# A change to a kernel

A Trainium2 kernel in Tile for eight cores. Each change is traced through the code before it is run; then its result is given, and at the end why.

## The inputs

From the reference program:

~~~python
D_MODEL = 1024
BATCH = 1
SEQ = 512
DEPTH = 2
GRID_W = 64
NA_WIN_ROWS = 8
NA_WIN_COLS = 16
NA_HEADS = 16
NA_HEAD_DIM = D_MODEL // NA_HEADS
MLA_HEADS = 16
MLA_Q_RANK = 384
MLA_KV_RANK = 256
MLA_NOPE = 64
MLA_ROPE = 32
MLA_V = 64
ROPE_BASE = 10000.0
Q_BLOCK = 128
PLE_DIM = 256
EPS = 1e-6
N_MIXERS = 2
N_A = (DEPTH + 1) // 2
N_B = DEPTH // 2
kernel_name = "hybrid_natten_mla_encoder"
_drawn_inputs = setup_float32
def setup_float32(seed: int = 0) -> dict:
    key = jax.random.key(0)
    ks = jax.random.split(key, 20)
    f32 = jnp.float32
    def w(k, shape, fan_in):
        return jax.random.normal(k, shape, f32) * fan_in ** -0.5
    def gain(k, shape):
        return 1.0 + 0.05 * jax.random.normal(k, shape, f32)
    na_in = 4 * NA_HEADS * NA_HEAD_DIM
    mla_in = MLA_Q_RANK + MLA_KV_RANK + MLA_ROPE + MLA_HEADS * MLA_V
    return {
        "x": jax.random.normal(ks[0], (BATCH, SEQ, D_MODEL), f32),
        "p": jax.random.normal(ks[1], (DEPTH, BATCH, SEQ, PLE_DIM), f32),
        "norm_g": gain(ks[2], (DEPTH, D_MODEL)),
        "na_w_in": w(ks[3], (N_A, D_MODEL, na_in), D_MODEL),
        "na_rpb": 0.1 * jax.random.normal(ks[4], (N_A, NA_HEADS, 2 * NA_WIN_ROWS - 1, 2 * NA_WIN_COLS - 1), f32),
        "na_w_out": w(ks[5], (N_A, NA_HEADS * NA_HEAD_DIM, D_MODEL), NA_HEADS * NA_HEAD_DIM),
        "mla_w_in": w(ks[6], (N_B, D_MODEL, mla_in), D_MODEL),
        "mla_q_norm": gain(ks[7], (N_B, MLA_Q_RANK)),
        "mla_w_qb": w(ks[8], (N_B, MLA_Q_RANK, MLA_HEADS * (MLA_NOPE + MLA_ROPE)), MLA_Q_RANK),
        "mla_kv_norm": gain(ks[9], (N_B, MLA_KV_RANK)),
        "mla_w_kvb": w(ks[10], (N_B, MLA_KV_RANK, MLA_HEADS * (MLA_NOPE + MLA_V)), MLA_KV_RANK),
        "mla_w_out": w(ks[11], (N_B, MLA_HEADS * MLA_V, D_MODEL), MLA_HEADS * MLA_V),
        "ple_norm": gain(ks[12], (DEPTH, D_MODEL)),
        "ple_w_gate": w(ks[13], (DEPTH, D_MODEL, D_MODEL), D_MODEL),
        "ple_w_proj": w(ks[14], (DEPTH, PLE_DIM, D_MODEL), PLE_DIM),
        "final_norm": gain(ks[15], (D_MODEL,)),
    }
def setup_float32(seed=0):
    import zlib
    import numpy as np
    out = dict(_drawn_inputs(seed))
    spreads = {}
    factors = {'norm_g': 6.554, 'na_rpb': 8.0, 'mla_q_norm': 8.0, 'mla_kv_norm': 8.0, 'ple_norm': 99.981}
    for name, (base, spread) in spreads.items():
        noise = np.random.default_rng([zlib.crc32(name.encode()), seed]).standard_normal(out[name].shape)
        drawn = base * np.exp(spread * noise) if base else spread * noise
        out[name] = __import__('jax').numpy.asarray(drawn.astype(out[name].dtype))
    for name, factor in factors.items():
        out[name] = (out[name] * factor).astype(out[name].dtype)
    return out
def setup_inputs():
    return {k: jnp.asarray(v).astype(jnp.bfloat16) for k, v in setup_float32(0).items()}
~~~

## The kernel

This version passes the check below.

~~~python
import numpy as np
from concourse.replica_groups import get_cc_xor_peer_info
from concourse import mybir
import concourse.bass as bass
BF = mybir.dt.bfloat16
F32 = mybir.dt.float32
F16 = mybir.dt.float16
F32R = mybir.dt.float32r
A = mybir.AluOpType
ACTF = mybir.ActivationFunctionType
AX = mybir.AxisListType
ET = mybir.EngineType
GROUPS = [list(range(8))]
EPS = 1e-6
SC = 96.0 ** -0.5
def input_shard_spec():
    c8 = ("core_a", "core_b", "hbm")
    return {
        "p": (None, None, c8, None),
        "na_rpb": (None, c8, None, None),
        "mla_w_qb": (None, None, c8),
        "mla_w_kvb": (None, None, c8),
    }
ALIAS = {
    "xall": "xT", "wo1": "wr", "wg1": "xw",
    "h1": "h0", "hp1": "hp", "th1": "gs", "t3": "t1", "x2": "hpg",
    "sz1": "zs", "z1t": "zth", "ph1": "rB", "ob": "th", "hg1": "hg",
    "q1_0": "qz0", "q1_1": "qz1", "k1_0": "kTp", "k1_1": "zf", "v1": "vTp", "go": "gz",
    "oall": "wcl", "kraw0": "dlo", "kraw1": "dhi", "D": "BM", "pj1": "wk4",
}
def _tables():
    import ml_dtypes
    bf = ml_dtypes.bfloat16
    ident = np.eye(128, dtype=np.float32)
    rev = ident[::-1].copy()
    mask = np.zeros((128, 3, 32), np.float32)
    for ti, b in enumerate((0, 1, 3)):
        for pr in range(128):
            col = 16 * b + 15 - pr % 16
            st = min(max(col - 8, 0), 48)
            for cc in range(32):
                kc = 16 * b - 8 + cc
                if not (st <= kc < st + 16):
                    mask[pr, ti, cc] = -1e9
    pos = np.arange(512, dtype=np.float32)
    inv = (1.0 / (10000.0 ** (np.arange(0, 32, 2, dtype=np.float32) / 32))).astype(np.float32)
    ang = pos[:, None] * inv[None, :]
    c, s = np.cos(ang).T, np.sin(ang).T
    cs = np.concatenate([c, c, -s, s], 0)
    cs = (np.concatenate([cs, cs], 0) / 16).astype(np.float16)
    bfc = np.concatenate([ident, rev, mask.reshape(128, 96)], 1).astype(bf)
    c32 = np.concatenate([c, c], 0)
    s32 = np.concatenate([-s, s], 0)
    csk = np.stack([np.tile(c32, (4, 1)), np.tile(s32, (4, 1))], 1).astype(np.float32)
    return bfc, cs, csk
def kernel(tc, ins, outs):
    nc = tc.nc
    bfc_np, cs_np, csk_np = _tables()
    bfc_d = nc.inline_tensor(bfc_np, name="bfc")
    cs_d = nc.inline_tensor(cs_np, name="csd")
    csk_d = nc.inline_tensor(csk_np, name="cskd")
    out = outs[0]
    sync, act, dve, pool, pe = nc.sync, nc.scalar, nc.vector, nc.gpsimd, nc.tensor
    def after(inst, dep):
        tc.add_manual_dep(inst.ins, dep.ins.name,
                          mybir.DependencyInfo(mybir.DependencyClass.Sync, mybir.DependencyReason.DATA), reason="gate")
    with tc.sbuf_pool(name="sb", bufs=1) as P, tc.psum_pool(name="ps", bufs=1) as PS, \
            tc.manual_schedule(engines={ET.PE, ET.DVE, ET.Activation, ET.Pool, ET.SP}):
        def T(shape, dt, name, bufs=1):
            return P.tile(shape, dt, name=name, tag=ALIAS.get(name, name), bufs=bufs)
        def ptile(tag, bufs):
            return lambda shape, name, dt=F32: PS.tile(shape, dt, name=name, tag=tag, bufs=bufs)
        mmps, tpps, sps, smps = ptile("mm", 2), ptile("tp", 2), ptile("s", 2), ptile("sm", 2)
        wz = T([128, 512], BF, "warm")
        dve.memset(wz[:], 0.0)
        one1 = T([1, 1], F32, "one1")
        dve.memset(one1[:], 1.0)
        rpT = T([128, 2, 249], BF, "rpT")
        dve.memset(rpT[:], 0.0)
        epst = T([128, 1], F32, "epst")
        dve.memset(epst[:], EPS)
        dum = T([1, 1], F32, "dum")
        mh = T([128, 1], F32, "mh")
        dve.memset(mh[:], -0.5)
        def table(func):
            act.activation(dum[:], one1[:], func)
        table(ACTF.Sqrt)
        def warm(n, ps=None, cols=512):
            if ps is None:
                ps = smps([128, 512], "fill")
            for _ in range(n):
                pe.matmul(ps[:, 0:cols], lhsT=wz[:, 0:128], rhs=wz[:, 0:cols], start=True, stop=True)
        x = ins["x"][0]
        bfc = T([128, 352], BF, "bfc")
        xw = T([128, 8192], BF, "xw")
        xt = [xw[:, 1024 * t:1024 * t + 1024] for t in range(4)]
        wb = [xw[:, 4096 + 1024 * j:5120 + 1024 * j].rearrange("p (k n) -> p k n", k=8) for j in range(4)]
        grow = T([37, 128], BF, "grow")
        sync.dma_start(out=xt[0], in_=x[0:128, :])
        sync.dma_start(out=bfc[:], in_=bfc_d[:, :])
        sync.dma_start(out=grow[0:16, :], in_=ins["norm_g"].rearrange("i (k p) -> (i k) p", p=128))
        for t in range(1, 4):
            sync.dma_start(out=xt[t], in_=x[128 * t:128 * t + 128, :])
        pid = sync.partition_id()
        w_in = ins["na_w_in"][0].rearrange("(k p) n -> p k n", p=128)
        rpb = ins["na_rpb"]
        def window(h, a, n, b, m, lo, hi):
            sync.dma_start(out=rpT[16 * a + b:16 * (a + n - 1) + b + m, h, lo:hi],
                           in_=bass.AP(rpb, 465 * h - 8 + 31 * a + b + lo, [[31, n], [1, m], [1, hi - lo]]))
        for j in range(4):
            for s in range(2):
                sync.dma_start(out=wb[j][:, 4 * s:4 * s + 4, :],
                               in_=w_in[:, 4 * s:4 * s + 4, bass.ds(pid * 128 + 1024 * j, 128)])
            if j == 1:
                window(0, 1, 7, 0, 16, 0, 249)
                window(1, 0, 7, 0, 16, 0, 249)
                window(0, 0, 1, 0, 8, 8, 249)
                window(0, 0, 1, 8, 8, 0, 249)
                window(1, 7, 1, 0, 8, 0, 249)
                window(1, 7, 1, 8, 8, 0, 241)
        xo = T([64, 1024], BF, "xo")
        sync.dma_start(out=xo[:], in_=x[bass.ds(pid * 64, 64), :])
        po = T([64, 2, 256], BF, "po")
        sync.dma_start(out=po[:], in_=ins["p"][:, 0].rearrange("i t c -> t i c"))
        sync.dma_start(out=grow[16:32, :], in_=ins["ple_norm"].rearrange("i (k p) -> (i k) p", p=128))
        sync.dma_start(out=grow[32:35, :], in_=ins["mla_q_norm"][0].rearrange("(k p) -> k p", p=128))
        sync.dma_start(out=grow[35:37, :], in_=ins["mla_kv_norm"][0].rearrange("(k p) -> k p", p=128))
        def loadw(src, kt, n, name, split, gate=None):
            t = T([128, kt, n], BF, name)
            v = src.rearrange("(k p) n -> p k n", p=128)
            st = kt // split
            for s in range(split):
                i = sync.dma_start(out=t[:, s * st:(s + 1) * st, :], in_=v[:, s * st:(s + 1) * st, :])
                if gate is not None and s == 0:
                    after(i, gate)
            return t
        w1v = ins["mla_w_in"][0].rearrange("(k p) n -> p k n", p=128)
        pj0 = loadw(ins["ple_w_proj"][0], 2, 1024, "pj0", 2)
        wkr = T([128, 8, 32], BF, "wkr")
        sync.dma_start(out=wkr[:], in_=w1v[:, :, 640:672])
        wo0 = loadw(ins["na_w_out"][0], 8, 1024, "wo0", 8)
        wg0 = T([128, 8, 1024], BF, "wg0")
        wg0v = ins["ple_w_gate"][0].rearrange("(k p) n -> p k n", p=128)
        NG = 4
        for s in range(NG):
            sync.dma_start(out=wg0[:, s, :], in_=wg0v[:, s, :])
        idb, rev = bfc[:, 0:128], bfc[:, 128:256]
        maskc = bfc[:, 256:352].rearrange("p (t c) -> p t c", t=3)
        warm(5)
        gps = smps([128, 16], "gps", BF)
        pe.transpose(gps[:], grow[0:16, :], idb[0:16, 0:16])
        gT0 = T([128, 16], F32, "gT0")
        dve.tensor_copy(gT0[:], gps[:])
        zf = T([128, 640], F32, "zf")
        qz = [T([128, 512], F32R, f"qz{h}") for h in range(2)]
        kTp = T([128, 8, 80], F32R, "kTp")
        vTp = T([128, 5, 8, 16], F16, "vTp")
        id16 = T([128, 128], F16, "id16")
        ones16 = T([128, 128], F16, "ones16")
        idf = T([128, 128], F32, "idf")
        onesf = T([128, 128], F32, "onesf")
        onesr = T([128, 128], F32R, "onesr")
        pool.memset(zf[:], 0.0)
        pool.memset(ones16[:], 1.0)
        pool.memset(onesf[:], 1.0)
        pool.tensor_copy(qz[0][64:128, :], zf[64:128, 0:512])
        pool.tensor_copy(qz[1][0:64, :], zf[0:64, 0:512])
        pool.tensor_copy(kTp[:].rearrange("p a b -> p (a b)"), zf[:])
        pool.memset(vTp[:], 0.0)
        pool.tensor_copy(onesr[:], onesf[:])
        pool.tensor_copy(id16[:], idb)
        pool.tensor_copy(idf[:], idb)
        ss = T([128, 4], F32, "ss")
        xT = T([128, 8, 512], F32R, "xT")
        wra = T([128, 4, 8, 128], F32R, "wr")
        wr = [wra[:, j] for j in range(4)]
        qp = mmps([128, 512], "qp")
        for t in range(4):
            jk = T([128, 1024], BF, "junk", bufs=2)
            act.activation(jk[:], xt[t], ACTF.Square, accum_out=ss[:, t:t + 1])
            tp = tpps([128, 8, 128], f"xtp{t}", BF)
            for k in range(8):
                pe.transpose(tp[:, k, :], xt[t][:, 128 * k:128 * k + 128], idb)
            if t in (1, 2):
                warm(2, qp)
            for lo, hi in (((0, 4), (4, 8)) if t == 0 else ((0, 8),)):
                dve.tensor_tensor(xT[:, lo:hi, 128 * t:128 * t + 128], tp[:, lo:hi],
                                  gT0[:, lo:hi].unsqueeze(2).broadcast_to([128, hi - lo, 128]), A.mult)
        rt = T([128, 4], F32, "rt")
        act.activation(rt[:], ss[:], ACTF.Sqrt, scale=1.0 / 1024, bias=epst[:])
        table(ACTF.Exp)
        rstd = T([128, 4], F32, "rstd")
        dve.reciprocal(rstd[:], rt[:])
        rhi = T([128, 4], F32R, "rhi")
        rlo = T([128, 4], F32, "rlo")
        dve.tensor_copy(rhi[:], rstd[:])
        dve.tensor_tensor(rlo[:], rstd[:], rhi[:], A.subtract)
        dhi = T([128, 4, 128], F32R, "dhi")
        dlo = T([128, 4, 128], F32R, "dlo")
        BM = T([128, 3, 2, 2, 8, 16], BF, "BM")
        for j in (0, 1):
            for k4 in range(4):
                pool.tensor_copy(wr[j][:, 2 * k4:2 * k4 + 2, :], wb[j][:, 2 * k4:2 * k4 + 2, :])
        CL = 0.125
        NP = ((0, 64), (64, 0))
        rB = T([128, 512], F32, "rB")
        r3d = rB[:].rearrange("p (r c) -> p r c", r=8)
        gT = T([128, 37], F32, "gT")
        gTc = T([128, 5], F32, "gTc")
        xoT = T([128, 8, 64], F16, "xoT")
        pT = T([128, 2, 2, 64], BF, "pT")
        pleB0 = T([128, 8, 64], F16, "pleB0")
        g1B = T([128, 8, 64], F16, "g1B")
        pleB1 = T([128, 8, 64], F16, "pleB1")
        wk4 = T([128, 8, 2, 128], BF, "wk4")
        pair = T([128, 64], F32, "pair")
        csx = T([128, 2, 512], F16, "csx")
        selz = T([128, 2, 128], F32, "selz")
        selb = T([128, 2, 128], F32R, "selb")
        vt = T([128, 5, 128], F16, "vt")
        zs = T([128, 512], F32, "zs")
        zth = T([128, 512], F32, "zth")
        sz = T([128, 512], F32, "sz")
        gz = T([128, 512], F16, "gz")
        o0 = T([128, 8, 64], F16, "o0")
        ccA = tc.collective(replica_groups=GROUPS, shared_outs=[o0[:]], sems=1)
        cA = ccA.__enter__()
        N = {n: [None] * 4 for n in ("S", "nm", "Pm", "rs", "ri", "di", "tp", "PT", "OT")}
        X = {}
        def proj(ps, j, ks=range(8), lo=0, hi=512):
            for k in ks:
                pe.matmul(ps[:, lo:hi], lhsT=wr[j][:, k, :], rhs=xT[:, k, lo:hi], start=(k == 0), stop=(k == 7))
        proj(qp, 0, lo=0, hi=256)
        proj(qp, 0, lo=256, hi=512)
        kp = mmps([128, 512], "kp")
        def n_dhi():
            dve.tensor_tensor(dhi[:], idf[:].unsqueeze(1).broadcast_to([128, 4, 128]),
                              rhi[:].unsqueeze(2).broadcast_to([128, 4, 128]), A.mult)
            for t in range(2):
                act.mul(dlo[:, t, :], idf[:], rlo[:, t:t + 1])
            dve.tensor_tensor(dlo[:, 2:4], idf[:].unsqueeze(1).broadcast_to([128, 2, 128]),
                              rlo[:, 2:4].unsqueeze(2).broadcast_to([128, 2, 128]), A.mult)
        def n_ka():
            proj(kp, 1, range(5, 8))
        def n_kb():
            proj(kp, 1, range(0, 5))
        def n_rBmm():
            X["rBp"] = smps([128, 512], "rBp")
            for e, d in enumerate((dhi, dlo)):
                pe.matmul(X["rBp"][:], lhsT=onesr[:], rhs=d[:].rearrange("p t c -> p (t c)"), start=(e == 0), stop=(e == 1))
        def n_rB():
            act.copy(rB[:], X["rBp"][:])
        def n_qz(h):
            sl = slice(64 * h, 64 * h + 64)
            dve.tensor_tensor(qz[h][sl].rearrange("p (b r c) -> p b r c", b=4, r=8),
                              qp[sl, :].rearrange("p (r b c) -> p b r c", r=8, b=4),
                              rB[sl, :].rearrange("p (r b c) -> p b r c", r=8, b=4), A.mult)
        def n_kT():
            dve.scalar_tensor_tensor(kTp[:, :, 8:72], kp[:].rearrange("p (r c) -> p r c", r=8), 0.125, r3d, A.mult, A.mult)
        def castw(j, i, eng):
            if eng == "ACT":
                act.copy(wr[j][:, 4 * i:4 * i + 4, :], wb[j][:, 4 * i:4 * i + 4, :])
            else:
                for k in (2 * i, 2 * i + 1):
                    pool.tensor_copy(wr[j][:, 2 * k:2 * k + 2, :], wb[j][:, 2 * k:2 * k + 2, :])
        def n_w2(i):
            castw(2, i, "ACT")
        def n_w3(i):
            castw(3, i, "ACT")
        def n_gp():
            X["gp"] = smps([128, 37], "gps2", BF)
            pe.transpose(X["gp"][:], grow[:], idb[0:37, 0:37])
        def n_gT():
            dve.tensor_copy(gT[:], X["gp"][:])
        def n_gTc():
            dve.tensor_scalar(gTc[:], gT[:, 32:37], CL, None, A.mult)
        def n_xo():
            X["xo"] = tpps([128, 8, 64], "xop", BF)
            for k in range(8):
                pe.transpose(X["xo"][:, k, :], xo[:, 128 * k:128 * k + 128], idb[0:64, 0:64])
        def n_xoT():
            act.copy(xoT[:], X["xo"][:])
        def n_pt():
            X["pt"] = tpps([128, 2, 2, 64], "ptp", BF)
            for i in range(2):
                for k in range(2):
                    pe.transpose(X["pt"][:, i, k, :], po[:, i, 128 * k:128 * k + 128], idb[0:64, 0:64])
        def n_pT():
            dve.tensor_scalar(pT[:], X["pt"][:], 0.5, None, A.mult)
        def n_B(th):
            ty, h = divmod(th, 10)
            base = rpT[:, h, :]
            for hf in range(2):
                tv = bass.AP(base.tensor, base.offset + 16 * hf, [list(base.ap[0]), [31, 8], [1, 16]])
                pool.tensor_tensor(BM[:, ty, h, hf], tv,
                                   maskc[:, ty, 16 * hf:16 * hf + 16].unsqueeze(1).broadcast_to([128, 8, 16]), A.add)
        def gain(t, c0):
            pool.tensor_copy(t[:], gT[:, c0:c0 + 8].unsqueeze(2).broadcast_to([128, 8, 64]))
        def n_pb0():
            gain(pleB0, 16)
        def n_g1B():
            gain(g1B, 8)
        def n_pb1():
            gain(pleB1, 24)
        def rope_cols(o, n, sc):
            wk4v = wk4[:].rearrange("p k m (e c) -> p k m e c", e=4)
            pool.tensor_copy(wk4v[:, :, o // 128, :, o % 128:o % 128 + n],
                             wkr[:, :, sc:sc + n].unsqueeze(2).broadcast_to([128, 8, 4, n]))
        def n_wk4a():
            rope_cols(0, 32, 0)
        def n_wk4b():
            rope_cols(128, 16, 16)
        def n_wk4c():
            rope_cols(144, 16, 0)
        def n_pair():
            pool.tensor_tensor(pair[:], idf[:, 0:64], idf[:, 64:128], A.add)
        def n_csx():
            pool.memset(csx[0:64, 0, :], 1.0 / 16)
            pool.memset(csx[64:128, 1, :], 1.0 / 16)
        def n_sel():
            pool.memset(selz[:], 0.0)
            for h in range(2):
                n0, p0 = NP[h]
                pool.memset(selz[0:64, h, n0:n0 + 64], 1.0)
                pool.memset(selz[64:128, h, p0:p0 + 64], 1.0)
            pool.tensor_copy(selb[:], selz[:])
        def n_S(b):
            S = N["S"][b] = (sps if b < 2 else smps)([128, 2, 256], f"S{b}")
            for h in range(2):
                pe.matmul(S[:, h, :], lhsT=rev, rhs=BM[:, (0, 1, 1, 2)[b], h].rearrange("p a b c -> p (a b c)"), start=True, stop=False)
                pe.matmul(S[:, h, :], lhsT=qz[h][:, 128 * b:128 * b + 128],
                          rhs=kTp[:, :, 16 * b:16 * b + 32].rearrange("p r (f c) -> p f r c", f=2), start=False, stop=True)
        def n_m(b):
            N["nm"][b] = T([128, 2], F32, "nm", bufs=4)
            dve.tensor_reduce(N["nm"][b][:], N["S"][b][:], AX.X, A.max, negate=True)
        def n_e(b):
            N["Pm"][b] = T([128, 2, 256], F16, "Pm", bufs=3)
            N["rs"][b] = T([128, 2], F32, "rs", bufs=4)
            for h in range(2):
                act.activation(N["Pm"][b][:, h, :], N["S"][b][:, h, :], ACTF.Exp, bias=N["nm"][b][:, h:h + 1], scale=1.0,
                               accum_out=N["rs"][b][:, h:h + 1])
        def n_r(b):
            N["ri"][b] = T([128, 2], F32, "ri", bufs=4)
            dve.reciprocal(N["ri"][b][:], N["rs"][b][:])
        def n_d(b):
            N["di"][b] = T([128, 2, 128], F16, "di", bufs=3)
            (dve if b in (0, 1) else pool).tensor_tensor(
                N["di"][b][:], id16[:].unsqueeze(1).broadcast_to([128, 2, 128]),
                N["ri"][b][:].unsqueeze(2).broadcast_to([128, 2, 128]), A.mult)
        def n_t(b):
            tp = N["tp"][b] = tpps([128, 2, 2, 128], f"ptp{b}")
            for h in range(2):
                for hf in range(2):
                    pe.matmul(tp[:, h, hf, :], lhsT=N["Pm"][b][:, h, 128 * hf:128 * hf + 128], rhs=N["di"][b][:, h, :],
                              start=True, stop=True)
        def n_P(b):
            N["PT"][b] = T([128, 2, 2, 128], F16, "PT", bufs=3)
            if b in (2,):
                dve.tensor_copy(N["PT"][b][:], N["tp"][b][:])
            else:
                act.copy(N["PT"][b][:], N["tp"][b][:])
        def n_O(b):
            OT = N["OT"][b] = (mmps if b < 2 else sps)([128, 128], f"OT{b}")
            for hf in range(2):
                for h in range(2):
                    pe.matmul(OT[64 * h:64 * h + 64, :], lhsT=vt[:, b + hf, 64 * h:64 * h + 64],
                              rhs=N["PT"][b][:, h, hf, :], start=(hf == 0), stop=(hf == 1))
        def n_g(b):
            X["g"] = dve.scalar_tensor_tensor(gz[:].rearrange("p (r c) -> p r c", r=8)[:, :, 16 * b:16 * b + 16],
                                              N["OT"][b][:].rearrange("p (r c) -> p r c", r=8), 0.5,
                                              sz[:].rearrange("p (r c) -> p r c", r=8)[:, :, 16 * b:16 * b + 16], A.mult, A.mult)
        def n_va():
            X["vp"] = mmps([128, 512], "vp")
            proj(X["vp"], 2, range(0, 4))
        def n_vb():
            proj(X["vp"], 2, range(4, 8))
        def n_vT():
            v3d = X["vp"][:].rearrange("p (r c) -> p r c", r=8)
            dve.tensor_tensor(vTp[:, 1:4], v3d[:, :, 8:56].rearrange("p r (t c) -> p t r c", t=3),
                              r3d[:, :, 8:56].rearrange("p r (t c) -> p t r c", t=3), A.mult)
            dve.tensor_tensor(vTp[:, 0, :, 8:16], v3d[:, :, 0:8], r3d[:, :, 0:8], A.mult)
            dve.tensor_tensor(vTp[:, 4, :, 0:8], v3d[:, :, 56:64], r3d[:, :, 56:64], A.mult)
        def n_vtp():
            X["vtp"] = tpps([128, 5, 128], "vtp", F16)
            for t in range(5):
                pe.transpose(X["vtp"][:, t, :], vTp[:, t].rearrange("p r c -> p (r c)"), id16[:])
        def n_vt():
            dve.tensor_copy(vt[:], X["vtp"][:])
        def n_za():
            X["zp"] = mmps([128, 512], "zp")
            proj(X["zp"], 3, range(0, 4))
        def n_zb():
            proj(X["zp"], 3, range(4, 8))
        def n_zs():
            dve.tensor_tensor(zs[:], X["zp"][:], rB[:], A.mult)
        def n_zth():
            act.activation(zth[:], zs[:], ACTF.Tanh, scale=0.5)
        def n_sz():
            dve.scalar_tensor_tensor(sz[:], zth[:], 1.0, zs[:], A.add, A.mult)
        def n_w():
            warm(2)
        NE = {n[2:]: f for n, f in locals().items() if n[:2] == "n_"}
        for step in (
            "B00 dhi B01 rBmm kb rB B11 w20 qz1 pair w21 B10 ka qz0 w30 B21 "
            "va w31 kT B20 S0 csx xo m0 gp S2 xoT gT pt e0 S1 m2 "
            "pb1 vb pb0 m1 e2 wk4a r0 pT S3 d0 e1 gTc vT t0 sel za "
            "P0 r2 m3 g1B vtp r1 e3 d2 d1 zb vt wk4c r3 d3 t1 zs "
            "t2 P1 wk4b P2 zth O1 t3 sz O0 P3 O2 g0 O3 g1 g2 w "
            "g3 "
        ).split():
            if step in NE:
                NE[step]()
            else:
                n = next(n for n in (step[:-1], step[:-2]) if n in NE)
                NE[n](int(step[len(n):]))
        g_last = X["g"]
        pp0 = smps([128, 8, 64], "pp0")
        for n in range(8):
            for k in range(2):
                pe.matmul(pp0[:, n, :], lhsT=pj0[:, k, 128 * n:128 * n + 128], rhs=pT[:, 0, k, :], start=(k == 0), stop=(k == 1))
        table(ACTF.Sqrt)
        ph0 = T([128, 8, 64], F16, "ph0")
        act.copy(ph0[:], pp0[:])
        inc = cA.remote_dma_broadcast_einops(o0[:], gz[:].rearrange("p (s f) -> p s f", s=8), remote_sem=cA.sems[0],
                                             rearrange="R p S f -> S p R f")
        cA.wait_inc(cA.sems[0], inc, acquire=[o0[:]])
        ccA.__exit__(None, None, None)
        call = T([128, 8, 3, 64], F16, "call")
        kall = T([128, 8, 3, 64], F16, "kall")
        rall = T([128, 8, 4], F32, "rall")
        xall = T([128, 8, 8, 64], F16, "xall")
        ccB = tc.collective(replica_groups=GROUPS, shared_outs=[call[:], kall[:], rall[:], xall[:]], sems=4)
        cB = ccB.__enter__()
        for s in range(NG, 8):
            i = sync.dma_start(out=wg0[:, s, :], in_=wg0v[:, s, :])
            if s == NG:
                after(i, g_last)
        wcl = T([128, 8, 640], BF, "wcl")
        for s in range(4):
            sync.dma_start(out=wcl[:, 2 * s:2 * s + 2, :], in_=w1v[:, 2 * s:2 * s + 2, 0:640])
        csk = T([128, 2, 64], F32, "csk")
        sync.dma_start(out=csk[:], in_=csk_d[:, :, bass.ds(pid * 64, 64)])
        wqb = T([128, 3, 192], BF, "wqb")
        sync.dma_start(out=wqb[:], in_=ins["mla_w_qb"][0].rearrange("(k p) n -> p k n", p=128))
        wkvb = T([128, 2, 256], BF, "wkvb")
        sync.dma_start(out=wkvb[:], in_=ins["mla_w_kvb"][0].rearrange("(k p) n -> p k n", p=128))
        for h in range(2):
            sl = slice(64 - 64 * h, 128 - 64 * h)
            sync.dma_start(out=csx[sl, h, :], in_=cs_d[sl, :])
        wzh = T([128, 8, 128], BF, "wzh")
        ph0g = T([128, 8, 64], F16, "ph0g")
        pool.tensor_tensor(ph0g[:], ph0[:], g1B[:], A.mult)
        H2 = ((0, 4), (4, 8))
        def matT(w, act_t, name):
            res = []
            for a, (lo, hi) in enumerate(H2):
                ps = mmps([128, 4, 64], f"{name}{a}")
                for m in range(lo, hi):
                    for k in range(8):
                        pe.matmul(ps[:, m - lo, :], lhsT=w[:, k, 128 * m:128 * m + 128], rhs=act_t[:, k, :],
                                  start=(k == 0), stop=(k == 7))
                res.append(ps)
            return res
        yps = matT(wo0, o0, "yp")
        h0 = T([128, 8, 64], F32, "h0")
        hg = T([128, 8, 64], F16, "hg")
        sq = T([128, 8, 64], F16, "sq", bufs=2)
        for a, (lo, hi) in enumerate(H2):
            dve.tensor_tensor(h0[:, lo:hi], yps[a][:], xoT[:, lo:hi], A.add)
            dve.tensor_tensor(hg[:, lo:hi], h0[:, lo:hi], pleB0[:, lo:hi], A.mult)
            act.activation(sq[:, lo:hi], h0[:, lo:hi], ACTF.Square, scale=1.0 / 32)
        hp = T([128, 8, 64], F16, "hp")
        pool.tensor_tensor(hp[:], h0[:], ph0[:], A.add)
        hpg = T([128, 8, 64], F16, "hpg")
        pool.tensor_tensor(hpg[:], hp[:], g1B[:], A.mult)
        gps_ = [mmps([128, 4, 64], f"gp{a}") for a in range(2)]
        def gate0(a, ks):
            for m in range(4 * a, 4 * a + 4):
                for k in ks:
                    pe.matmul(gps_[a][:, m - 4 * a, :], lhsT=wg0[:, k, 128 * m:128 * m + 128], rhs=hg[:, k, :],
                              start=(k == 0 and m == 4 * a), stop=(k == 7), skip_group_check=True)
        gate0(0, range(0, 4))
        gate0(1, range(0, 4))
        s0 = smps([128, 64], "s0")
        for m in range(8):
            pe.matmul(s0[:], lhsT=ones16[:], rhs=sq[:, m, :], start=(m == 0), stop=(m == 7))
        gate0(0, range(4, 8))
        gate0(1, range(4, 8))
        rt0 = T([128, 64], F32, "rt0")
        act.activation(rt0[:], s0[:], ACTF.Sqrt, bias=epst[:])
        table(ACTF.Exp)
        r0 = T([128, 64], F32, "r0")
        dve.reciprocal(r0[:], rt0[:])
        gs = T([128, 8, 64], F32, "gs")
        th = T([128, 8, 64], F16, "th")
        t1 = T([128, 8, 64], F16, "t1")
        x1g = T([128, 8, 64], F16, "x1g")
        for a, (lo, hi) in enumerate(H2):
            dve.tensor_tensor(gs[:, lo:hi], gps_[a][:], r0[:].unsqueeze(1).broadcast_to([128, 4, 64]), A.mult)
            act.activation(th[:, lo:hi], gs[:, lo:hi], ACTF.Tanh, scale=0.5)
        table(ACTF.Sqrt)
        for a, (lo, hi) in enumerate(H2):
            dve.tensor_tensor(t1[:, lo:hi], th[:, lo:hi], ph0g[:, lo:hi], A.mult)
            dve.tensor_tensor(x1g[:, lo:hi], t1[:, lo:hi], hpg[:, lo:hi], A.add)
        t2 = T([128, 8, 64], F16, "t2")
        dve.tensor_tensor(t2[:], th[:], ph0[:], A.mult)
        x1 = T([128, 8, 64], F16, "x1")
        dve.tensor_tensor(x1[:], t2[:], hp[:], A.add)
        cpq = mmps([128, 3, 64], "cpq")
        cpk = mmps([128, 2, 64], "cpk")
        kr = smps([128, 2, 64], "kr")
        warm(7, cpq[:].rearrange("p m t -> p (m t)"), 192)
        def latent(ks, start):
            for ps, w, n in ((kr, [wk4[:, :, m, :] for m in range(2)], 2),
                             (cpk, [wcl[:, :, 128 * m:128 * m + 128] for m in (3, 4)], 2),
                             (cpq, [wcl[:, :, 128 * m:128 * m + 128] for m in range(3)], 3)):
                for m in range(n):
                    for k in ks:
                        pe.matmul(ps[:, m, :], lhsT=w[m][:, k, :], rhs=x1g[:, k, :], start=(k == 0 and m == 0), stop=(k == 7),
                                  skip_group_check=True)
        latent(range(0, 4), True)
        latent(range(4, 8), False)
        csend = T([128, 3, 64], F16, "csend")
        ksend = T([128, 3, 64], F16, "ksend")
        csq = T([128, 5, 64], F16, "csq")
        sq1 = T([128, 8, 64], F16, "sq", bufs=2)
        act.activation(sq1[:], x1[:], ACTF.Square, scale=1.0 / 32)
        krt = T([128, 2, 64], F32, "krt")
        dve.tensor_tensor(krt[:], kr[:], csk[:], A.mult)
        act.activation(csq[:, 3:5, :], cpk[:], ACTF.Square, scale=1.0 / 16)
        dve.tensor_tensor(ksend[:, 0:2, :], cpk[:], gTc[:, 3:5].unsqueeze(2).broadcast_to([128, 2, 64]), A.mult)
        dve.tensor_tensor(ksend[:, 2, :], krt[:, 0, :], krt[:, 1, :], A.add)
        act.activation(csq[:, 0:3, :], cpq[:], ACTF.Square, scale=1.0 / 16)
        c_last = dve.tensor_tensor(csend[:], cpq[:], gTc[:, 0:3].unsqueeze(2).broadcast_to([128, 3, 64]), A.mult)
        W1 = {}
        def slab(name, key, j, s, e, gate=None):
            if key not in W1:
                W1[key] = T([128, 2 if key == "pj1" else 8, 1024], BF, key)
            i = sync.dma_start(out=W1[key][:, s:e, :],
                               in_=ins[name][j].rearrange("(k p) n -> p k n", p=128)[:, s:e, :])
            if gate is not None:
                after(i, gate)
        inck = cB.remote_dma_broadcast_einops(kall[:].rearrange("p r m t -> p r (m t)"), ksend[:].rearrange("p m t -> p (m t)"),
                                              remote_sem=cB.sems[3], repeat="R p f -> S p R f")
        inc0 = cB.remote_dma_broadcast_einops(call[:].rearrange("p r m t -> p r (m t)"), csend[:].rearrange("p m t -> p (m t)"),
                                              remote_sem=cB.sems[0], repeat="R p f -> S p R f")
        wq1 = T([128, 3, 2, 128], BF, "wq1")
        wkn = T([128, 2, 2, 64], BF, "wkn")
        wqv = wqb[:].rearrange("p k (h c) -> p k h c", h=2)
        wkv = wkvb[:].rearrange("p k (h c) -> p k h c", h=2)
        for h in range(2):
            n0, p0 = NP[h]
            for (d, c, n) in ((n0, 0, 64), (p0, 64, 32), (p0 + 32, 80, 16), (p0 + 48, 64, 16)):
                pool.tensor_copy(wq1[:, :, h, d:d + n], wqv[:, :, h, c:c + n])
        pool.tensor_copy(wkn[:], wkv[:, :, :, 0:64])
        st = smps([128, 3], "st")
        for c, (src, lo, n) in enumerate(((sq1, 0, 8), (csq, 0, 3), (csq, 3, 2))):
            for m in range(n):
                for e in range(2):
                    pe.matmul(st[64 * e:64 * e + 64, c:c + 1], lhsT=src[:, lo + m, :], rhs=ones16[:, 0:1],
                              start=(m == 0), stop=(m == n - 1))
        kps = mmps([128, 512], "k1p")
        warm(6, kps)
        vv = T([128, 3], F32, "vv")
        ep = T([128, 1], F32, "ep")
        dve.tensor_scalar(vv[:, 0:1], st[:, 0:1], EPS, None, A.add)
        dve.tensor_scalar(ep[:], st[:, 0:1], EPS, EPS * EPS, A.mult, A.add)
        dve.tensor_scalar(vv[:, 1:2], st[:, 1:2], 256.0 / 384, ep[:], A.mult, A.add)
        dve.tensor_scalar(vv[:, 2:3], st[:, 2:3], ep[:], None, A.add)
        sv = T([128, 3], F32, "sv")
        act.activation(sv[:], vv[:], ACTF.Sqrt)
        table(ACTF.Exp)
        rr = T([128, 3], F32, "rr")
        dve.reciprocal(rr[:], sv[:])
        QS = 1.0 / 16
        rsend = T([128, 4], F32, "rsend")
        dve.tensor_scalar(rsend[:, 0:1], rr[:, 1:2], SC / (CL * QS), None, A.mult)
        dve.tensor_scalar(rsend[:, 1:2], rr[:, 1:2], -SC / (CL * QS), None, A.mult)
        dve.tensor_scalar(rsend[:, 3:4], rr[:, 2:3], 1.0 / CL, None, A.mult)
        dve.tensor_scalar(rsend[0:64, 2:3], rr[0:64, 2:3], 1.0 / CL, None, A.mult)
        r_last = dve.tensor_copy(rsend[64:128, 2:3], rr[64:128, 0:1])
        inc = cB.remote_dma_broadcast_einops(rall[:], rsend[:], remote_sem=cB.sems[1], repeat="R p f -> S p R f")
        cB.wait_inc(cB.sems[3], inck, acquire=[kall[:]])
        cB.wait_inc(cB.sems[0], inc0, acquire=[call[:]])
        cB.wait_inc(cB.sems[1], inc, acquire=[rall[:]])
        dz = T([64, 64], F32, "dz")
        dz_last = dve.tensor_scalar(dz[:], idf[0:64, 0:64], rr[0:64, 0:1], None, A.mult)
        rzp = smps([128, 64], "rzp")
        pe.matmul(rzp[:], lhsT=onesf[0:64, :], rhs=dz[:], start=True, stop=True)
        r1B = T([128, 64], F32, "r1B")
        act.copy(r1B[:], rzp[:])
        def wts1():
            for s in range(2):
                i = sync.dma_start(out=wzh[:, 4 * s:4 * s + 4, :], in_=w1v[:, 4 * s:4 * s + 4, bass.ds(pid * 128 + 672, 128)])
                if s == 0:
                    after(i, dz_last)
            slab("ple_w_proj", "pj1", 1, 0, 1)
            for k in range(8):
                slab("mla_w_out", "wo1", 0, k, k + 1, W1["xn"] if k == 0 else None)
            for k in range(4):
                if k == 3:
                    slab("ple_w_proj", "pj1", 1, 1, 2)
                slab("ple_w_gate", "wg1", 1, k, k + 1)
            fgB = W1["fgB"] = T([128, 512], BF, "fgB")
            for hf in range(2):
                sync.dma_start(out=fgB[64 * hf:64 * hf + 64, :],
                               in_=bass.AP(ins["final_norm"], 512 * hf, [[0, 64], [1, 512]]))
        def wts2():
            for k in range(4, 8):
                slab("ple_w_gate", "wg1", 1, k, k + 1, W1["go"] if k == 4 else None)
        kraw = [T([128, 512], F32, f"kraw{h}") for h in range(2)]
        q1 = [T([128, 512], F16, f"q1_{h}") for h in range(2)]
        k1 = [T([128, 512], F16, f"k1_{h}") for h in range(2)]
        for k in range(2):
            pe.matmul(kps[:], lhsT=wkn[:, k].rearrange("p h d -> p (h d)"), rhs=kall[:, :, k, :], start=(k == 0), stop=(k == 1))
        psc = T([128, 4, 4], F32, "psc")
        D = T([128, 8, 64], F32R, "D")
        x1n = T([128, 8, 64], F16, "x1n")
        rk = [tpps([128, 512], f"rk{h}") for h in range(2)]
        qps = [sps([128, 512], f"q1p{h}") for h in range(2)]
        v1 = T([128, 4, 128], F16, "v1")
        v1p = mmps([128, 4, 128], "v1p")
        z1t = T([128, 512], F32, "z1t")
        sz1 = T([128, 512], F32, "sz1")
        go = T([128, 512], F16, "go")
        o1r = T([128, 8, 64], F16, "o1r")
        RND = [(0, 0), (0, 1), (1, 0), (1, 1), (0, 2), (1, 2), (0, 3), (1, 3)]
        M = {n: [None] * 8 for n in ("S", "mx", "nb", "Pm", "rs", "ri", "di", "tp", "PT")}
        def e_D(_):
            dve.tensor_tensor(D[:], pair[:].unsqueeze(1).broadcast_to([128, 8, 64]), rall[:, :, 2:3].broadcast_to([128, 8, 64]), A.mult)
        def e_psc(_):
            for e in range(2):
                pool.tensor_copy(psc[64 * e:64 * e + 64], rall[64 * e:64 * e + 64, e::2, :])
        def e_x1n(_):
            W1["xn"] = dve.tensor_tensor(x1n[:], x1g[:], r1B[:].unsqueeze(1).broadcast_to([128, 8, 64]), A.mult)
        def e_xall(_):
            inc2 = cB.remote_dma_broadcast_einops(xall[:].rearrange("p r k t -> p r (k t)"), x1n[:].rearrange("p k t -> p (k t)"),
                                                  remote_sem=cB.sems[2], repeat="R p f -> S p R f")
            cB.wait_inc(cB.sems[2], inc2, acquire=[xall[:]])
            ccB.__exit__(None, None, None)
            W1["ccC"] = tc.collective(replica_groups=GROUPS, shared_outs=[o1r[:]], sems=1)
            W1["cC"] = W1["ccC"].__enter__()
            wts1()
        def e_kr(h):
            n0 = NP[h][0]
            act.copy(kraw[h][n0:n0 + 64, :], kps[n0:n0 + 64, :])
        def e_rp(h):
            p0 = NP[h][1]
            pool.tensor_copy(kraw[h][p0:p0 + 64, :].rearrange("p (r t) -> p r t", r=8), kall[p0:p0 + 64, :, 2, :])
        def e_qmm(h):
            for k in range(3):
                pe.matmul(qps[h][:], lhsT=wq1[:, k, h, :], rhs=call[:, :, k, :], start=(k == 0), stop=(k == 2))
        def e_rk(h):
            pe.matmul(rk[h][:], lhsT=selb[:, h, :], rhs=D[:].rearrange("p r t -> p (r t)"), start=True, stop=True)
        def e_q(h):
            dve.tensor_tensor(q1[h][:], qps[h][:], csx[:, h, :], A.mult)
        def e_k(h):
            dve.tensor_tensor(k1[h][:], kraw[h][:], rk[h][:], A.mult)
        def e_vmm(t):
            for k in range(2):
                for e in range(2):
                    pe.matmul(v1p[64 * e:64 * e + 64, t, :].rearrange("p (h d) -> p h d", h=2), lhsT=kall[:, 2 * t + e, k, :],
                              rhs=wkv[:, k, :, 64:128], start=(k == 0), stop=(k == 1))
        def e_v(t):
            act.mul(v1[:, t, :], v1p[:, t, :], psc[:, t, 3:4])
        def e_S(R):
            h, b = RND[R]
            S = M["S"][R] = (sps if R % 2 else smps)([128, 512], f"T{R}")
            pe.matmul(S[:], lhsT=q1[h][:, 128 * b:128 * b + 128], rhs=k1[h][:], start=True, stop=True)
        def e_m(R):
            M["mx"][R] = T([128, 1], F32, "mx1", bufs=4)
            dve.tensor_reduce(M["mx"][R][:], M["S"][R][:], AX.X, A.max)
        def e_n(R):
            M["nb"][R] = T([128, 1], F32, "nb1", bufs=4)
            dve.tensor_scalar(M["nb"][R][:], M["mx"][R][:], psc[:, RND[R][1], 1:2], None, A.mult)
        def e_e(R):
            M["Pm"][R] = T([128, 512], F16, "Pm1", bufs=4)
            M["rs"][R] = T([128, 1], F32, "rs1", bufs=4)
            act.activation(M["Pm"][R][:], M["S"][R][:], ACTF.Exp, bias=M["nb"][R][:], scale=psc[:, RND[R][1], 0:1],
                           accum_out=M["rs"][R][:])
        def e_r(R):
            M["ri"][R] = T([128, 1], F32, "ri1", bufs=4)
            dve.reciprocal(M["ri"][R][:], M["rs"][R][:])
        def e_d(R):
            M["di"][R] = T([128, 128], F16, "di1", bufs=4)
            (dve if R in (7,) else pool).tensor_scalar(M["di"][R][:], id16[:], M["ri"][R][:], None, A.mult)
        def e_t(R):
            tp = M["tp"][R] = tpps([128, 4, 128], f"qtp{R}")
            for kk in range(4):
                pe.matmul(tp[:, kk, :], lhsT=M["Pm"][R][:, 128 * kk:128 * kk + 128], rhs=M["di"][R][:], start=True, stop=True)
        def e_P(R):
            M["PT"][R] = T([128, 4, 128], F16, "PT1", bufs=4)
            if R in (0, 3, 4, 6):
                dve.tensor_copy(M["PT"][R][:], M["tp"][R][:])
            else:
                act.copy(M["PT"][R][:], M["tp"][R][:])
        def e_O(R):
            h, b = RND[R]
            if "a" not in W1:
                W1["a"] = mmps([128, 256], "O1a")
            if b > 1 and "b" not in W1:
                W1["b"] = sps([128, 256], "O1b")
            for kk in range(4):
                pe.matmul(W1["ab"[b // 2]][64 * h:64 * h + 64, 128 * (b % 2):128 * (b % 2) + 128],
                          lhsT=v1[:, kk, 64 * h:64 * h + 64], rhs=M["PT"][R][:, kk, :], start=(kk == 0), stop=(kk == 3))
        def z_ps():
            if "z" not in W1:
                W1["z"] = mmps([128, 512], "z1p")
            return W1["z"]
        def e_w(_):
            warm(2, z_ps())
        def e_z(k):
            pe.matmul(z_ps()[:], lhsT=wzh[:, k, :], rhs=xall[:, :, k, :], start=(k == 0), stop=(k == 7))
        def e_zt(_):
            act.activation(z1t[:], z_ps()[:], ACTF.Tanh, scale=0.5)
        def e_sz(_):
            dve.scalar_tensor_tensor(sz1[:], z1t[:], 1.0, z_ps()[:], A.add, A.mult)
        def e_go(e):
            W1["go"] = dve.scalar_tensor_tensor(go[:, 256 * e:256 * e + 256], W1["ab"[e]][:], 0.5, sz1[:, 256 * e:256 * e + 256], A.mult, A.mult)
        EMIT = {n[2:]: f for n, f in locals().items() if n[:2] == "e_"}
        for step in (
            "rp0 v0mm kr0 v3mm q0mm psc D kr1 rp1 v3 x1n rk0 q1mm q0 xall k0 "
            "rk1 v1mm q1 v1 S0 S1 m0 v2mm w0 v2 k1 w1 n0 m1 S2 e0 "
            "S3 m2 v0 z0 S4 n1 r0 n2 z1 e1 m3 d0 z2 m4 e2 S5 "
            "z3 n3 t0 n4 e3 r1 m5 z4 d1 z5 r2 e4 S6 r3 n5 d2 "
            "t1 P0 S7 P1 d3 r4 m6 t2 e5 z6 d4 m7 t3 O1 P2 O0 "
            "n6 n7 z7 e6 r5 P3 t4 d5 O2 e7 r6 P4 t5 d6 O3 P5 "
            "r7 t6 d7 zt O4 P6 t7 O5 P7 sz O6 O7 go0 go1 "
        ).split():
            i = next((c for c in step[1:] if c.isdigit() and step != "x1n"), "")
            EMIT[step.replace(i, "") if i else step](int(i or 0))
        pq = sps([128, 512], "pq")
        for k in range(2):
            for hf in range(2):
                pe.matmul(pq[64 * hf:64 * hf + 64, :], lhsT=pT[:, 1, k, :], rhs=W1["pj1"][:, k, 512 * hf:512 * hf + 512],
                          start=(k == 0), stop=(k == 1))
        hq = sps([128, 512], "hq")
        for k in range(2):
            for hf in range(2):
                pe.matmul(hq[64 * hf:64 * hf + 64, :], lhsT=pT[:, 1, k, :], rhs=W1["pj1"][:, k, 512 * hf:512 * hf + 512],
                          start=(k == 0), stop=False, skip_group_check=True)
        wts2()
        cC = W1["cC"]
        inc = cC.remote_dma_broadcast_einops(o1r[:], go[:].rearrange("p (s f) -> p s f", s=8), remote_sem=cC.sems[0],
                                             rearrange="R p S f -> S p R f")
        cC.wait_inc(cC.sems[0], inc, acquire=[o1r[:]])
        W1["ccC"].__exit__(None, None, None)
        oallt = T([128, 2, 8, 256], BF, "oall")
        oall = [oallt[:, e] for e in range(2)]
        ccD = tc.collective(replica_groups=GROUPS, shared_outs=[oallt[:]], sems=2)
        cD = ccD.__enter__()
        yps = matT(W1["wo1"], o1r, "yq")
        h1 = T([128, 8, 64], F32, "h1")
        hg1 = T([128, 8, 64], F16, "hg1")
        h16 = T([128, 8, 64], F16, "h16")
        sq2 = T([128, 8, 64], F16, "sq", bufs=2)
        for a, (lo, hi) in enumerate(H2):
            dve.tensor_tensor(h1[:, lo:hi], yps[a][:], x1[:, lo:hi], A.add)
            dve.tensor_tensor(hg1[:, lo:hi], h1[:, lo:hi], pleB1[:, lo:hi], A.mult)
            act.activation(sq2[:, lo:hi], h1[:, lo:hi], ACTF.Square, scale=1.0 / 16)
            pool.tensor_copy(h16[:, lo:hi], h1[:, lo:hi])
        g1 = [mmps([128, 256], f"g1p{e}") for e in range(2)]
        def gate1(e, ks):
            for k in ks:
                for hf in range(2):
                    pe.matmul(g1[e][64 * hf:64 * hf + 64, :], lhsT=hg1[:, k, :],
                              rhs=W1["wg1"][:, k, 512 * hf + 256 * e:512 * hf + 256 * e + 256], start=(k == 0), stop=(k == 7))
        gate1(0, range(0, 4))
        gate1(1, range(0, 4))
        s1 = smps([128, 1], "s1")
        for k in range(8):
            for hf in range(2):
                pe.matmul(s1[64 * hf:64 * hf + 64, :], lhsT=sq2[:, k, :], rhs=ones16[:, 0:1], start=(k == 0), stop=(k == 7))
        ve = T([128, 1], F32, "ve")
        dve.tensor_scalar(ve[:], s1[:], 4 * EPS, None, A.add)
        r2h = T([128, 1], F32, "r2h")
        pool.tensor_tensor(r2h[:], ve[:], mh[:], A.pow)
        gate1(0, range(4, 8))
        gate1(1, range(4, 8))
        for k in range(4):
            for hf in range(2):
                pe.matmul(hq[64 * hf:64 * hf + 64, 128 * k:128 * k + 128], lhsT=h16[:, 4 * hf + k, :], rhs=id16[:],
                          start=False, stop=True, skip_group_check=True)
        sl = [slice(256 * e, 256 * e + 256) for e in range(2)]
        th1 = T([128, 512], F16, "th1")
        t3 = T([128, 512], F16, "t3")
        x2 = T([128, 512], F16, "x2")
        jk2 = T([128, 512], F32, "jk2")
        sf = [T([128, 1], F32, f"sf{e}") for e in range(2)]
        sfp = smps([128, 1], "sfp")
        for e in range(2):
            act.activation(th1[:, sl[e]], g1[e][:], ACTF.Tanh, scale=r2h[:])
        table(ACTF.Sqrt)
        for e in range(2):
            dve.tensor_tensor(t3[:, sl[e]], th1[:, sl[e]], pq[:, sl[e]], A.mult)
        for e in range(2):
            dve.tensor_tensor(x2[:, sl[e]], t3[:, sl[e]], hq[:, sl[e]], A.add)
        act.activation(jk2[:, sl[0]], x2[:, sl[0]], ACTF.Square, accum_out=sf[0][:])
        dve.scalar_tensor_tensor(jk2[:, sl[1]], x2[:, sl[1]], 1.0, x2[:, sl[1]], A.mult, A.mult, accum_out=sf[1][:])
        for e in range(2):
            for hf in range(2):
                pe.matmul(sfp[64 * hf:64 * hf + 64, :], lhsT=pair[:], rhs=sf[e][:], start=(e == 0), stop=(e == 1))
        x2g = T([128, 512], F16, "x2g")
        dve.tensor_tensor(x2g[:], x2[:], W1["fgB"][:], A.mult)
        rt3 = T([128, 1], F32, "rt3")
        act.activation(rt3[:], sfp[:], ACTF.Sqrt, scale=1.0 / 1024, bias=epst[:])
        r3 = T([128, 1], F32, "r3")
        dve.reciprocal(r3[:], rt3[:])
        ob = T([128, 512], BF, "ob")
        for e in range(2):
            dve.tensor_scalar(ob[:, 256 * e:256 * e + 256], x2g[:, 256 * e:256 * e + 256], r3[:], None, A.mult)
        ov = out[0].rearrange("(r t) (h n) -> h t r n", r=8, h=2)
        for arm in tc.SwitchCoreId([mybir.EngineType.Pool, mybir.EngineType.SP, mybir.EngineType.Activation], n=512):
            r = arm.logical % 8
            peer = get_cc_xor_peer_info(arm.logical, r, node_id_4=arm.node_id_4)
            if r:
                for e in range(2):
                    cD.remote_dma(oallt[:, e, r], ob[:, 256 * e:256 * e + 256], remote_sem=cD.sems[e],
                                  pid=peer.peer_pid, routing_id=peer.peer_routing_id, dma_engine_mask=peer.peer_dma_mask)
                continue
            cD.wait_entry_barrier(synchronizes=[oallt[:]])
            sync.dma_start(out=ov[:, :, 0, :], in_=ob[:])
            got = sum(bin(get_cc_xor_peer_info(arm.logical + k, k, node_id_4=arm.node_id_4).peer_dma_mask).count("1")
                      for k in range(1, 8))
            for e in range(2):
                sl = slice(256 * e, 256 * e + 256)
                cD.wait_inc(cD.sems[e], got, acquire=[oall[e]])
                sync.dma_start(out=ov[0][:, 1:8, sl], in_=oall[e][0:64, 1:8])
                act.dma_start(out=ov[1][:, 1:8, sl], in_=oall[e][64:128, 1:8])
        ccD.__exit__(None, None, None)
~~~

## The check

Each version is built for the chip and then run in the instruction-level simulator with its race detector on. The run must end, and the outputs must be finite and agree with the reference within bounds. A version can fail by a data race, a semaphore race, a deadlock, NaN or inf, wrong values, a read of memory that it has not written, or a refusal by the build. The simulator fills memory that was never written with NaN and refuses most reads of bytes that still belong to an earlier tile. Tile gives a tile its slot at its first write; tiles of one tag take their slots in the order in which the code first writes them, while other ready work may be reordered; a deadlock over slots is found when the kernel is built.

## Change 1, to the kernel above

~~~diff
--- before.py
+++ after.py
@@ -163,8 +163,6 @@
         pool.memset(zf[:], 0.0)
         pool.memset(ones16[:], 1.0)
         pool.memset(onesf[:], 1.0)
-        pool.tensor_copy(qz[0][64:128, :], zf[64:128, 0:512])
-        pool.tensor_copy(qz[1][0:64, :], zf[0:64, 0:512])
         pool.tensor_copy(kTp[:].rearrange("p a b -> p (a b)"), zf[:])
         pool.memset(vTp[:], 0.0)
         pool.tensor_copy(onesr[:], onesf[:])
@@ -251,8 +249,10 @@
         def n_rB():
             act.copy(rB[:], X["rBp"][:])
         def n_qz(h):
-            sl = slice(64 * h, 64 * h + 64)
-            dve.tensor_tensor(qz[h][sl].rearrange("p (b r c) -> p b r c", b=4, r=8),
+            if h == 0:
+                return
+            sl = slice(0, 128)
+            dve.tensor_tensor(qz[0][sl].rearrange("p (b r c) -> p b r c", b=4, r=8),
                               qp[sl, :].rearrange("p (r b c) -> p b r c", r=8, b=4),
                               rB[sl, :].rearrange("p (r b c) -> p b r c", r=8, b=4), A.mult)
         def n_kT():
@@ -328,8 +328,8 @@
             S = N["S"][b] = (sps if b < 2 else smps)([128, 2, 256], f"S{b}")
             for h in range(2):
                 pe.matmul(S[:, h, :], lhsT=rev, rhs=BM[:, (0, 1, 1, 2)[b], h].rearrange("p a b c -> p (a b c)"), start=True, stop=False)
-                pe.matmul(S[:, h, :], lhsT=qz[h][:, 128 * b:128 * b + 128],
-                          rhs=kTp[:, :, 16 * b:16 * b + 32].rearrange("p r (f c) -> p f r c", f=2), start=False, stop=True)
+                pe.matmul(S[:, h, :], lhsT=qz[0][64 * h:64 * h + 64, 128 * b:128 * b + 128],
+                          rhs=kTp[64 * h:64 * h + 64, :, 16 * b:16 * b + 32].rearrange("p r (f c) -> p f r c", f=2), start=False, stop=True)
         def n_m(b):
             N["nm"][b] = T([128, 2], F32, "nm", bufs=4)
             dve.tensor_reduce(N["nm"][b][:], N["S"][b][:], AX.X, A.max, negate=True)
~~~

### Trace

1. The hunks.
 - First hunk: removes the two `pool.tensor_copy` calls that wrote zeros into `qz[0][64:128, :]` and `qz[1][0:64, :]`.
 - Second hunk: `n_qz(0)` becomes empty. `n_qz(1)` writes all 128 partitions of `qz[0]` from `qp` and `rB`.
 - Third hunk: in `n_S`, the score matmul contracts 64 partitions, `64*h` to `64*h+63`, of `qz[0]` and `kTp`. It still writes `S[:, h, :]`, in a tile of 2 x 256 fp32 = 2048 bytes, one bank. Tag `qz1` now has a tile that nothing writes.

2. Who writes every byte of `qz[0]` before S0 reads it? The step list runs `rB`, `B11`, `w20`, `qz1`, then later `qz0`, `kT`, `B20`, `S0`. With `sl = slice(0, 128)`, step `qz1` writes 128 x 512 elements: the output view is b=4, r=8, c=16, and 4*8*16 = 512. The `qz0` step returns. No unwritten partition remains, and the removed zeros have no reader left.

3. Are `qz1`'s inputs ready? `qp` is completed by `proj(qp, 0, lo=0, hi=256)` and `proj(qp, 0, lo=256, hi=512)` before the step loop. `rB` is written by `act.copy(rB[:], X["rBp"][:])` at step `rB`, ahead of `qz1`. Tile derives the cross-engine waits from these accesses. The operands are one PSUM and one SBUF input, both starting at partition 0, with an SBUF output. The Trainium skill's PSUM page limits VectorE to one PSUM tensor input, which is met.

4. Does the arithmetic keep its meaning? Formerly `qz[0]` held head 0 in rows 0-63 and zeros below, and `qz[1]` the reverse, against all 128 rows of `kTp`. Now h=0 sums rows 0-63 and h=1 rows 64-127. The dropped products were all zero times finite data. For b=0 the columns are 0:128 and the key window is 0:32; for b=2, 256:384 and 32:64; for b=3, 384:512 and 48:80, inside kTp's 80. `kTp` pads 0:8 and 72:80 still come from the retained copy of `zf`. The values match.

5. Are the operands legal? For h=1 both `lhsT` and `rhs` start at partition 64 with 64 rows, and the output starts at partition 0 with M=128 and N=256. The tensor-engine page allows row starts 0/32/64/96 and wants both operands to agree. Both remain F32R. The moving view keeps its f, r, c dims.

6. Can the two row tiles collide in one bank? The h=0 score matmul uses rows 0-63 and the h=1 one rows 64-127, and both write the bank of S. The Trainium skill's PSUM page says different row tiles must not write one bank at the same time, and Tile gives only queue order there. The PE order for each b is: `rev` h0 (128 rows), score h0 (rows 0-63), `rev` h1 (128 rows), score h1 (rows 64-127). The two partial-row matmuls are never adjacent: `lhsT=rev` for h=1 occupies both row halves between them. It shares rows with each neighbour, and matmuls start and end in program order. The overlap needed for the collision is therefore not present in this order. What a detector makes of partial and full tiles mixed in one bank is not printed, so some doubt remains.

7. Accumulation flags: `rev` h1 with `start=True` clears the bank's bits, but h0's group has by then issued its `stop=True` matmul, so nothing later accumulates into columns 0-255. Score h1 follows its own `rev` and adds, setting no new start. That closes on the order inside the `for h` loop.

8. Slots. `qp` in tag `mm` is now released after `qz1`, earlier than before, so `va`, which needs that slot, waits for less. `q1_0` reuses `qz0` after the last `n_S`. Tag `qz1` has an unwritten tile: a slot is taken at first write, so it takes none, and `q1_1` is the first tile to be written there. `zf` loses two readers and is still released before `k1_1`. No cycle appears.

9. Neighbours: on Pool, the `kTp` copy now follows the memsets directly, with Tile's dependency on `zf` retained. On DVE the wider `qz1` stands before `qz0`'s old place, and no wait was tied to the removed work by hand.

10. Weighing: the data, coverage, alignment and slots hold. The riskiest access is score h1 on rows 64-127 into the bank that score h0 wrote, closed by the full-height `rev` matmul between them. The forecast is a pass, with a bank conflict report as the main alternative.

Verdict before the run: it passes the check (chance of passing: 72 in 100).

### Result

The version failed with a data race.

~~~text
concourse.bass_interp.WorkerRaceCondition: Worker process crashed during simulation: 1 (exit code 1), 2 (exit code 1), 3 (exit code 1), 4 (exit code 1), 5 (exit code 1), 6 (exit code 1), 7 (exit code 1), 8 (exit code 1)
Worker 1 raised bass_rust.PsumBankConflict: PSUM bank conflict (core 0): PE WRITE(S0_349) and the earlier PE WRITE(S0_349) both use PSUM bank 6, partitions 0-31, and nothing orders them: the earlier instruction is PE instruction #117 and engine PE is only synchronized with PE instructions through #110. PSUM collision: two Tensor Engine matmuls from different row tiles (stationary operands at SBUF partitions 0 and 64, tiling mode 64x128) write the same PSUM bank quadrant (partitions 0-127 and 0-127) without ordering. The PE array runs different row tiles of one tiling mode concurrently; on trn2 [cut]
Prior Instruction I-351 :  PE Matmult wait:S[DVE_88]>=18 out=[dt.float32@S0_349_set:[[512, 128], [1, 256]]] in=[dt.float32r@kTp_178_set:[[640, 64], [16, 2], [80, 8], [1, 16]], dt.float32r@qz0_176_set:[[512, 64], [1, 128]]] start_tensor_calc=False stop_tensor_calc=True tile_size=(64, 128) tile_position=(0, 0)  layer=timed_kernel
Current Instruction I-353 :  PE Matmult out=[dt.float32@S0_349_set+256:[[512, 128], [1, 256]]] in=[dt.float32r@kTp_178_set+40960:[[640, 64], [16, 2], [80, 8], [1, 16]], dt.float32r@qz0_176_set+32768:[[512, 64], [1, 128]]] start_tensor_calc=False stop_tensor_calc=True tile_size=(64, 128) tile_position=(64, 0)  update:S[PE_88]+=8 layer=timed_kernel
Prior Instruction Traceback:
File "kernel.py", line 415, in kernel
NE[n](int(step[len(n):]))
File "kernel.py", line 331, in n_S
pe.matmul(S[:, h, :], lhsT=qz[0][64 * h:64 * h + 64, 128 * b:128 * b + 128],
~~~

## Trying a fix

Step 6 names this pair but wrongly closes it with the `rev` matmul between. The message sets PE #117, `tile_position=(0, 0)`, against `tile_position=(64, 0)` in bank 6, with PE synchronized only through #110: queue order is no completion. Cut text is not used. A wait on head 0 must precede head 1.

~~~diff
--- before.py
+++ after.py
@@ -327,11 +327,13 @@
         def n_S(b):
             S = N["S"][b] = (sps if b < 2 else smps)([128, 2, 256], f"S{b}")
+            nm = N["nm"][b] = T([128, 2], F32, "nm", bufs=4)
             for h in range(2):
                 pe.matmul(S[:, h, :], lhsT=rev, rhs=BM[:, (0, 1, 1, 2)[b], h].rearrange("p a b c -> p (a b c)"), start=True, stop=False)
                 pe.matmul(S[:, h, :], lhsT=qz[0][64 * h:64 * h + 64, 128 * b:128 * b + 128],
                           rhs=kTp[64 * h:64 * h + 64, :, 16 * b:16 * b + 32].rearrange("p r (f c) -> p f r c", f=2), start=False, stop=True)
+                if h == 0:
+                    dve.tensor_reduce(nm[:, 0:1], S[:, 0, :], AX.X, A.max, negate=True)
         def n_m(b):
-            N["nm"][b] = T([128, 2], F32, "nm", bufs=4)
-            dve.tensor_reduce(N["nm"][b][:], N["S"][b][:], AX.X, A.max, negate=True)
+            dve.tensor_reduce(N["nm"][b][:, 1:2], N["S"][b][:, 1, :], AX.X, A.max, negate=True)
         def n_e(b):
             N["Pm"][b] = T([128, 2, 256], F16, "Pm", bufs=3)
~~~

Head 0's maximum now reads the bank after score h0, and Tile makes `rev` h1 wait for that read because two engines share the bank. PE thus learns through DVE that score h0 finished, for all four blocks. Four `nm` tiles still fit `bufs=4`, and PSUM use is unchanged. The DVE order S0, S2, `gT`, S1, S3 shows no cycle. The risks are a wait the detector does not credit, or a fault hidden so far in the 64-row F32R matmuls. Chance of passing: 86 in 100.

The patched version passed the check.

The run bears out that a wait on score h0 before head 1's matmuls satisfies the detector in all four blocks; the patched version was not run on a chip. The patch cures the fault: the Vector engine's read of head 0's maximum is real work that has to finish first. It gives up queueing `rev` h1 straight behind score h0, and splits one `tensor_reduce` per block into two. The contraction over 64 rows and the single query tile stay.

## Why change 1 failed

The rule is in the message and in the Trainium skill's PSUM page: matmuls from different row tiles of one tiling mode must not write one bank and quadrant without synchronization, and Tile gives only queue order there. Before the change both score matmuls took all 128 rows, with zeros in the other head's half, so no second row tile existed. The skill page records the collision on trn2, with error 1004 or wrong sums. Whether the full-height `rev` matmul keeps these two apart on a chip was not run.

The trace in hindsight. Step 6 went wrong. It quoted the right rule and the right pair, then closed with "The overlap needed for the collision is therefore not present in this order". It rested this on the `rev` matmul between them and on program-order completion. To the detector that is queue order only, which is enough for two TensorE instructions except across row tiles of one tiling mode. Two row tiles of one tiling mode that would write one bank and quadrant need separate PSUM tiles, or a wait or an explicit drain between them; the patched version keeps one tile and supplies the wait. Step 10 repeated the false closing while naming the true alternative.

Step 5's alignment claim is right as legality, but legal row starts are exactly what creates the row tiles. Step 8's point that `qp` is released after `qz1`, earlier than before, holds and has no part in the fault.

To carry over. When a change cuts a matmul's contraction to partition slices with different starts, check that the slices' outputs do not share a PSUM bank and quadrant, or that a real wait or an explicit drain stands between them; the detector does not credit an intervening full-height matmul.
